# A change to a kernel

A Trainium2 kernel in Tile. Each change is traced through the code before it is run; then its result is given, and at the end why.

## The inputs

From the reference program:

~~~python
D_MODEL = 1024
BATCH = 1
SEQ = 256
DEPTH = 2
N_MIXERS = 2
N_GLA_LAYERS = (DEPTH + 1) // 2
N_ATTN_LAYERS = DEPTH // 2
GRID_W = 64
GLA_HEADS = 4
GLA_KEY_DIM = D_MODEL // 2
GLA_VAL_DIM = D_MODEL
GLA_DK = GLA_KEY_DIM // GLA_HEADS
GLA_DV = GLA_VAL_DIM // GLA_HEADS
GLA_GATE_RANK = 16
GLA_GATE_NORMALIZER = 16.0
GLA_CHUNK = 64
GLA_IN_DIM = 2 * GLA_KEY_DIM + 2 * GLA_VAL_DIM + 2 * GLA_GATE_RANK
ATTN_HEAD_DIM = 128
ATTN_Q_HEADS = D_MODEL // ATTN_HEAD_DIM
ATTN_KV_HEADS = 2
ATTN_GROUP = ATTN_Q_HEADS // ATTN_KV_HEADS
ATTN_QKV_DIM = (ATTN_Q_HEADS + 2 * ATTN_KV_HEADS) * ATTN_HEAD_DIM
QUERY_BLOCK = 128
ROPE_THETA = 10000.0
ROPE_PAIRS_PER_AXIS = ATTN_HEAD_DIM // 4
D_FF = 2816
CONV_WIDTH = 3
NORM_EPS = 1e-6
N_A = (DEPTH + 1) // 2
N_B = DEPTH // 2
WIDTH = 3 * D_MODEL // 2
LRU_HEADS = 12
LRU_BLOCK = WIDTH // LRU_HEADS
CONV_A = 4
CONV_B = 3
LRU_C = 8.0
_drawn_inputs = setup_inputs
def setup_inputs(seed=0):
    out = dict(first_inputs(seed))
    for name, value in second_inputs(seed + 1).items():
        if name != "x":
            out[name + "_2"] = value
    return out
def setup_inputs(seed=0):
    import zlib
    import numpy as np
    out = dict(_drawn_inputs(seed))
    spreads = {}
    factors = {'norm_mix': 3.498,
     'norm_ffn': 4.679,
     'gla_norm': 7.648,
     'attn_q_norm': 8.0,
     'attn_k_norm': 8.0,
     'ffn_b_conv': 4.774,
     'norm_g_2': 3.184,
     'a_conv_b_2': 9.587,
     'a_gate_b_2': 33.029,
     'final_g_2': 8.026}
    for name, (base, spread) in spreads.items():
        noise = np.random.default_rng([zlib.crc32(name.encode()), seed]).standard_normal(out[name].shape)
        drawn = base * np.exp(spread * noise) if base else spread * noise
        out[name] = __import__('jax').numpy.asarray(drawn.astype(out[name].dtype))
    for name, factor in factors.items():
        out[name] = (out[name] * factor).astype(out[name].dtype)
    return out
~~~

## The kernel

This version passes the check below. Parts that the changes do not touch are left out, as marked.

~~~python
import math
import concourse.bass as bass
import concourse.tile as tile
from concourse import mybir
from concourse._compat import with_exitstack
F32 = mybir.dt.float32
F32R = mybir.dt.float32r
I32 = mybir.dt.int32
AF = mybir.ActivationFunctionType
ALU = mybir.AluOpType
AX = mybir.AxisListType
P = 128
T = 256
DM = 1024
KD = DM // P
DFF = 2816
KF = DFF // P
WID = 1536
KW = WID // P
EPS = 1e-6
VQ = 4
def _plan():
    chunks = []
    def pairs(units):
        for i in range(0, len(units), 2):
            chunks.append(units[i:i + 2])
    def cols(w, lay, nk, c0, n, r0=0):
        return [(w, lay, r0, nk, c0 + P * f, P) for f in range(n)]
    def down(w, lay, nk):
        if nk == KD:
            pairs(cols(w, lay, nk, 0, KD))
        elif nk == KF:
            pairs([(w, lay, r * P, n, P * f, P) for f in range(KD) for r, n in ((0, 8), (8, 7), (15, 7))])
        else:
            parts = [(f, 0) for f in range(4)] + [(f, 6) for f in range(4)]
            parts += [(f, r) for f in range(4, KD) for r in (0, 6)]
            pairs([(w, lay, r * P, 6, P * f, P) for f, r in parts])
    def ffn(lay):
        for i in range(KF):
            chunks.append([("ffn_w_up", lay, 0, KD, P * i, P), ("ffn_w_up", lay, 0, KD, DFF + P * i, P)])
        down("ffn_w_down", lay, KF)
    g = "gla_w_in"
    chunks.append([(g, 0, 0, KD, 3072, 32)])
    qk = [cols(g, 0, KD, 512 * i + P * h, 1) for h in range(4) for i in range(2)]
    chunks.extend(qk[:2])
    for i in range(2, 8, 2):
        chunks.append(qk[i] + qk[i + 1])
    pairs(cols(g, 0, KD, 2048, 4))
    for h in range(4):
        chunks.append([(g, 0, 0, 4, 1024 + 256 * h, 256), (g, 0, 512, 4, 1024 + 256 * h, 256)])
    pairs(cols(g, 0, KD, 2560, 4))
    down("gla_w_out", 0, KD)
    ffn(0)
    a = "attn_w_qkv"
    pairs(cols(a, 0, KD, 1024, 2))
    pairs(cols(a, 0, KD, 0, VQ))
    chunks.append([(a, 0, 0, 4, 1280, 256), (a, 0, 512, 4, 1280, 256)])
    pairs(cols(a, 0, KD, P * VQ, 8 - VQ))
    down("attn_w_out", 0, KD)
    ffn(1)
    r = "a_w_in_2"
    gates = [[("a_gate_w_2", 0, 512 * i, 4, 0, 256)] for i in range(3)]
    gate = lambda j, n=1: cols(r, 0, KD, P * j, n)
    conv = lambda j: cols(r, 0, KD, WID + P * j, 2)
    pairs(conv(0) + conv(2) + conv(4))
    chunks.append(gates[0])
    pairs(conv(6) + conv(8))
    chunks.append(gates[1])
    pairs(conv(10) + gate(0))
    chunks.append(gates[2])
    pairs(gate(1, 11))
    down("a_w_out_2", 0, KW)
    s = "b_w_in_2"
    for j in range(KW):
        chunks.append([(s, 0, 0, KD, WID + P * j, P), (s, 0, 0, KD, 2 * WID + P * j, P)])
        chunks.append([(s, 0, 0, KD, P * j, P), (s, 0, 0, KD, 3 * WID + P * j, P)])
    down("b_w_out_2", 0, KW)
    return chunks
def _ncols(u):
    return u[3] * u[5]
_VEC = [
    ("norm_mix", 16), ("norm_ffn", 16), ("norm_g_2", 16), ("final_g_2", 8),
    ("gla_b_gate_f", 4), ("gla_b_gate_b", 4), ("gla_norm", 2),
    ("ffn_w_conv", 6 * 2 * KF), ("ffn_b_conv", 2 * 2 * KF),
    ("attn_q_norm", 1), ("attn_k_norm", 1),
    ("a_conv_w_2", 4 * KW), ("a_conv_b_2", KW), ("a_gate_b_2", 2 * KW), ("a_lambda_2", KW),
    ("b_conv_w_2", 3 * KW),
]
_VOFF = {}
# ... lines 90 to 93 left out
NV = _nv
@with_exitstack
def kernel_body(ctx, tc, xT, wall, vecs_d, trig_d, mask_d, gatew_d, out):
    nc = tc.nc
    V, A, PE = nc.vector, nc.scalar, nc.tensor
    NRAW, NS, LA = 5, 6, 5
    cpool = ctx.enter_context(tc.tile_pool(name="cpool", bufs=1))
    rawp = ctx.enter_context(tc.tile_pool(name="rawp", bufs=NRAW))
    splp = ctx.enter_context(tc.tile_pool(name="splp", bufs=NS))
    widep = ctx.enter_context(tc.tile_pool(name="widep", bufs=44))
    slab = ctx.enter_context(tc.tile_pool(name="slab", bufs=14))
    smallp = ctx.enter_context(tc.tile_pool(name="smallp", bufs=24))
    psp = ctx.enter_context(tc.tile_pool(name="psp", bufs=8, space=bass.MemoryType.PSUM))
    ctx.enter_context(tc.manual_schedule())
    cnt = [0]
    def nm(s):
        cnt[0] += 1
        return f"{s}_{cnt[0]}"
    def S(s, dt=F32):
        return slab.tile([P, T], dt, tag="s", name=nm(s))
    def W(s, dt=F32):
        return widep.tile([P, 2 * T], dt, tag="w", name=nm(s))
    def small(s):
        return smallp.tile([P, 16], F32, tag="sm", name=nm(s))
    def bank(s):
        return psp.tile([P, 512], F32, tag="b", name=nm(s))
    def ubank(s):
        return psp.tile([P, 512], F32, tag="b", name=nm(s))[:, 0:T]
    def f32(t):
        return t.bitcast(F32)
    def tt(o, a, b, op):
        V.tensor_tensor(o, a, b, op=op)
    def ts(o, i, s, op=ALU.mult):
        V.tensor_scalar(out=o, in0=i, scalar1=s, scalar2=None, op0=op)
    def stt(o, a, s, b, op0=ALU.mult, op1=ALU.mult):
        V.scalar_tensor_tensor(o, a, s, b, op0=op0, op1=op1)
    sets = [None]
    def act(o, i, f, **kw):
        A.activation(o, i, f, **kw)
        if f not in (AF.Copy, AF.Identity, AF.Square, AF.Abs, AF.Relu, AF.Exp, AF.Ln):
            sets[0] = f
    L, R = slice(0, T), slice(T, 2 * T)
    B0, B1 = slice(0, P), slice(P, T)
    def halves(t):
        return t if isinstance(t, tuple) else (t[:, L], t[:, R])
    def by2(t):
        return t.rearrange("p (b t) -> p b t", b=2)
    xin = cpool.tile([P, 8 + KD * T], F32, name="xin")
    xall = xin[:, 8:]
    x = [xall[:, k * T:(k + 1) * T] for k in range(KD)]
    vecs = cpool.tile([P, NV], F32, name="vecs")
    trig = cpool.tile([P, 512], F32, name="trig")
    mask = cpool.tile([P, P], I32, name="mask")
    ident = cpool.tile([P, P], F32, name="ident")
    ones = cpool.tile([P, P], F32, name="ones")
    cst = cpool.tile([P, 2], F32, name="cst")
    L8 = cpool.tile([P, 2 * KW], F32, name="L8")
    c_eps, c_one = (cst[:, i:i + 1] for i in range(2))
    def vec(name, i=0, n=1):
        o = _VOFF[name] + i
        return vecs[:, o:o + n]
# ... lines 155 to 158 left out
    for c, us in enumerate(chunks):
        o = 0
        offs.append(off)
        for u in us:
            units.append((c, o, _ncols(u), u))
            o += _ncols(u)
        off += P * o
    NU = len(units)
    raws = {}
    hl = {}
    st = dict(dma=0, hi=0, lo=0, cur=0)
    def emit_dma():
        c = st["dma"]
        if c >= len(chunks):
            return
        st["dma"] += 1
        n = sum(_ncols(u) for u in chunks[c])
        t = rawp.tile([P, 2048], F32, tag="raw", name=nm("raw"))
        nc.sync.dma_start(out=t[:, :n], in_=wall[offs[c]:offs[c] + P * n].rearrange("(p c) -> p c", p=P))
        raws[c] = t
    def emit_hi(on_dve=False):
        u = st["hi"]
        st["hi"] += 1
        c, o, n, w = units[u]
        if w[0] == "a_gate_w_2":
            hl[u] = [raws[c]]
            return
        hi = splp.tile([P, 1024], F32R, tag="hi", name=nm("hi"))
        if on_dve:
            V.tensor_copy(hi[:, :n], raws[c][:, o:o + n])
        else:
            act(hi[:, :n], raws[c][:, o:o + n], AF.Copy)
        hl[u] = [hi]
    def emit_lo():
        u = st["lo"]
        st["lo"] += 1
        c, o, n, w = units[u]
        if w[0] == "a_gate_w_2":
            return
        hi = hl[u][0]
        lo = splp.tile([P, 1024], F32R, tag="lo", name=nm("lo"))
        tt(lo[:, :n], raws[c][:, o:o + n], f32(hi)[:, :n], ALU.subtract)
        hl[u].append(lo)
        if u + 1 >= NU or units[u + 1][0] != c:
            raws.pop(c)
            emit_dma()
    tasks = []
    def at(step, fn, post=0):
        cnt[0] += 1
        tasks.append((step, post, cnt[0], fn))
    def run_tasks(step, post):
        while True:
            due = sorted(t for t in tasks if (t[0], t[1]) <= (step, post))
            if not due:
                return
            tasks.remove(due[0])
            due[0][3]()
    def split_to(uh, ul):
        while st["hi"] <= min(uh, NU - 1):
            emit_hi()
        while st["lo"] <= min(ul, NU - 1):
            emit_lo()
    def step(mms, n=1):
        u = st["cur"]
        split_to(u + n - 1, u + n - 1)
        mms([hl.pop(u + i) for i in range(n)])
        last = u + n - 1
        st["cur"] = last
        run_tasks(last, 0)
        la = min(LA, 2 + last)
        split_to(last + la, last + la - 1)
        run_tasks(last, 1)
        st["cur"] = last + 1
    def mm3(ps, wh, wl, xh, xl, first, last):
        PE.matmul(ps, lhsT=wh, rhs=xh, start=first, stop=False)
        PE.matmul(ps, lhsT=wh, rhs=xl, start=False, stop=False)
        PE.matmul(ps, lhsT=wl, rhs=xh, start=False, stop=last)
    def fmaj(a, k0=0, nk=KD, ps=None):
        n, _, m = units[st["cur"]][3][3:6]
        p = ubank("pu") if ps is None else ps
        here = st["cur"]
        def mm(w):
            h, l = w[0]
            for k in range(n):
                s = slice(k * m, (k + 1) * m)
                mm3(p[:m], h[:, s], l[:, s], *halves(a[k0 + k]), k0 + k == 0, k0 + k == nk - 1)
        step(mm)
        return p, here
    def fgroup(a, n, plan):
        ps = [ubank("pu") for _ in range(n)]
        def mm(w):
            for e in plan:
                if callable(e):
                    e()
                    continue
                i, k0, k1 = e
                h, l = w[i]
                for k in range(k0, k1):
                    s = slice(k * P, (k + 1) * P)
                    mm3(ps[i], h[:, s], l[:, s], *halves(a[k]), k == 0, k == KD - 1)
        step(mm, n)
        return ps, st["cur"] - 1
    def fpair(a):
        ps, s = fgroup(a, 2, [(0, 0, KD - 1), (1, 0, KD - 1), (0, KD - 1, KD), (1, KD - 1, KD)])
        return ps[0], ps[1], s
    def tmaj(a, half, ps):
        here = st["cur"]
        def mm(w):
            h, l = w[0]
            for k in range(4):
                kk = half * 4 + k
                xh, xl = halves(a[kk])
                for b in range(2):
                    s = slice(b * P, (b + 1) * P)
                    w = slice(k * T, (k + 1) * T)
                    PE.matmul(ps[b], lhsT=xh[:, s], rhs=h[:, w], start=(kk == 0), stop=False)
                    PE.matmul(ps[b], lhsT=xh[:, s], rhs=l[:, w], start=False, stop=False)
                    PE.matmul(ps[b], lhsT=xl[:, s], rhs=h[:, w], start=False, stop=(kk == KD - 1))
        step(mm)
        return here
    def lnexp():
        if sets[0] != "lnexp":
            A.preload_act_table_set("natural_log_exp_and_others")
            sets[0] = "lnexp"
    def split_hi(src, s):
        t = W(s, F32R)
        act(t[:, L], src, AF.Copy)
        return t
    def split_lo(t, src):
        tt(t[:, R], src, f32(t)[:, L], ALU.subtract)
    def token_sums(acc, ps, c0):
        for b in range(2):
            PE.matmul(ps[:, c0 + 2 * b:c0 + 2 * b + 2], lhsT=acc[:, b * P:(b + 1) * P], rhs=ones[:, 0:2],
                      start=True, stop=True)
    def diag(cols, on_act=True):
        dg = S("dg")
        for b in range(2):
            o = dg[:, b * P:(b + 1) * P]
            if on_act:
                act(o, ident, AF.Copy, scale=cols[b])
            else:
                ts(o, ident, cols[b])
        return dg
    def spread(dg, p):
        for b in range(2):
            s = slice(b * P, (b + 1) * P)
            PE.matmul(p[:, s], lhsT=ones, rhs=dg[:, s], start=True, stop=True)
    def inv_rms(sq, n):
        p = bank("pn")[:, L]
        PE.matmul(p, lhsT=ones, rhs=sq, start=True, stop=True)
        y, t = S("rb"), S("nt")
        act(y, p, AF.Ln, scale=1.0 / n)
        act(y, y, AF.Exp, scale=-0.5)
        act(t, y, AF.Square)
        return y, t, p, -0.5 / n
    def inv_rms_end(st3):
        y, t, p, m = st3
        stt(t, p, m, t)
        stt(y, t, 1.5, y, ALU.add, ALU.mult)
        return y
    class Norm:
        def __init__(self, wname, w0):
            self.w = lambda k: vec(wname, w0 + k)
            self.act = [None] * KD
            self.sq = {}
            self.acc = None
            self.rb = None
        def hi(self, k):
            t = W("xw", F32R)
            act(t[:, L], x[k], AF.Copy, scale=self.w(k))
            self.act[k] = t
        def lo(self, k):
            t = self.act[k]
            stt(t[:, R], x[k], self.w(k), f32(t)[:, L], ALU.mult, ALU.subtract)
        def square(self, k):
            self.sq[k] = S("sq")
            act(self.sq[k], x[k], AF.Square)
        def add(self, k):
            sq = self.sq.pop(k)
            if self.acc is None:
                self.acc = sq
            elif k == 1:
                stt(self.acc, self.acc, DM * EPS / P, sq, ALU.add, ALU.add)
            else:
                tt(self.acc, self.acc, sq, ALU.add)
        def stage1(self):
            self.st = inv_rms(self.acc, DM)
        def stage2(self):
            self.rb = inv_rms_end(self.st)
        def cols(self):
            p = bank("pc")
            for b in range(2):
                PE.matmul(p[:, 2 * b:2 * b + 2], lhsT=self.rb[:, b * P:(b + 1) * P], rhs=ident[:, 0:2],
                          start=True, stop=True)
            self.col = small("col")
            act(self.col[:, 0:2], p[:, 0:4:2], AF.Copy)
        def begin(self, s):
            at(s, self.stage1)
            at(s, self.stage2, 1)
    def residual(f, p, nxt, s):
        def now():
            tt(x[f], p[:, L], x[f], ALU.add)
            nxt.hi(f)
            nxt.square(f)
        def later():
            nxt.lo(f)
            nxt.add(f)
        if f == KD - 4:
            at(s, lnexp, 1)
        if f < KD - 1:
            at(s, now, 1)
            at(s + 1, later)
        else:
            now()
            later()
            nxt.begin(s + 1)
    def out_proj(a, nxt, plan=None):
        nk = len(a)
        if nk == KW:
            ps = []
            for f in range(4):
                ps.append(fmaj(a, 0, nk)[0])
            for f in range(4):
                _, s = fmaj(a, 6, nk, ps[f])
                residual(f, ps[f], nxt, s + 1)
            for f in range(4, KD):
                p, _ = fmaj(a, 0, nk)
                _, s = fmaj(a, 6, nk, p)
                residual(f, p, nxt, s if f == KD - 1 else s + 1)
        else:
            ps, s = fgroup(a, 3, plan)
            for f in range(3):
                residual(f, ps[f], nxt, s)
            for f in range(3, KD):
                p, s = fmaj(a)
                residual(f, p, nxt, s)
    def newton(y, m, n):
        t = small("t")
        tt(t[:, :n], y[:, :n], y[:, :n], ALU.mult)
        tt(t[:, :n], t[:, :n], m[:, :n], ALU.mult)
        stt(y[:, :n], t[:, :n], 1.5, y[:, :n], ALU.add, ALU.mult)
    V.memset(ones, 1.0)
    lnexp()
    nc.sync.dma_start(out=xin[:, :8 + 2 * T], in_=xT[:, :8 + 2 * T])
    emit_dma()
    nc.sync.dma_start(out=xin[:, 8 + 2 * T:8 + 5 * T], in_=xT[:, 8 + 2 * T:8 + 5 * T])
    nc.sync.dma_start(out=xin[:, 8 + 5 * T:], in_=xT[:, 8 + 5 * T:])
    emit_dma()
    emit_dma()
    emit_dma()
    nc.sync.dma_start(out=ident, in_=trig_d[:, 512:640])
    nc.sync.dma_start(out=vecs, in_=vecs_d)
    gw_raw = [W("gwraw") for _ in range(2)]
    for i in range(2):
        nc.sync.dma_start(out=gw_raw[i][:96], in_=gatew_d[:, i * 512:(i + 1) * 512])
    emit_dma()
    nc.sync.dma_start(out=mask, in_=mask_d)
# ... lines 416 to 436 left out
    sq = [W("sq2") for _ in range(4)]
# ... lines 438 to 442 left out
    n0.acc = S("acc")
# ... lines 444 to 446 left out
    SC = 1.0 / 16.0
    gw = [W("gw", F32R) for _ in range(2)]
    qn, kn, gv, az_, la_, ek_, AA, og, sil = {}, {}, {}, {}, {}, {}, {}, {}, {}
# ... lines 450 to 452 left out
    def gw_split():
        ts(nbias[:, 0:8], vec("gla_b_gate_f", 0, 8), -1.0)
        for i in range(2):
            act(gw[i][:96], gw_raw[i][:96], AF.Copy)
            tt(gw[i][64:96], gw_raw[i][64:96], f32(gw[i])[64:96], ALU.subtract)
# ... lines 458 to 464 left out
    def evac_q(h, p):
        t = S("qn")
        stt(t, p, 1.0 / math.sqrt(P), n0.rb)
        qn[h] = t
    def evac_k(h, p):
        t = S("kn")
        tt(t, p, n0.rb, ALU.mult)
        kn[h] = t
# ... lines 473 to 485 left out
    def logsig(h):
        az, la = az_[h], la_[h]
        act(az, az, AF.Exp, scale=-1.0)
        act(az, az, AF.Ln, bias=c_one)
# ... lines 490 to 503 left out
    def exps(h):
        D, F = la_.pop(h)
        eq, ek, E = W("eq"), W("ek"), small("E")
        act(eq, D, AF.Exp, scale=-SC)
        act(ek, D, AF.Exp, scale=SC)
        act(E[:, 0:4], F[:, 0:4], AF.Exp, scale=-SC)
        ek_[h] = (eq, ek, E)
    def decayed(h):
        eq, ek, E = ek_[h]
        for t, src in ((eq, qn.pop(h)), (ek, kn.pop(h))):
            t3 = by2(t)
            tt(t3, t3, src.rearrange("p (o t) -> p o t", o=1).to_broadcast([P, 2, T]), ALU.mult)
    def crossed_q(h):
        eq, ek, E = ek_[h]
        c = W("cr")
        ts(c[:, 128:256], eq[:, 128:256], E[:, 2:3])
        ts(c[:, 0:128], eq[:, 256:384], E[:, 1:2])
        ek_[h] = (eq, ek, E, c)
    def crossed_k(h):
        eq, ek, E, c = ek_[h]
        act(c[:, 256:384], ek[:, 0:128], AF.Copy, scale=E[:, 0:1])
        act(c[:, 384:512], ek[:, 384:512], AF.Copy, scale=E[:, 3:4])
        ek_[h] = (eq, ek, c)
# ... lines 527 to 529 left out
        p0, p1 = bank("at"), bank("at")
# ... lines 531 to 537 left out
    def att_evac(h):
        p0, p1 = AA[h]
        a = W("A")
        act(a[:, L], p0[:, L], AF.Copy)
        act(a[:, R], p1[:, L], AF.Copy)
        AA[h] = (p0, p1, a)
    def att_mask(h):
        p0, p1, a = AA[h]
        V.copy_predicated(out=a[:, 0:128], mask=mask, data=p0[:, 256:384])
        V.copy_predicated(out=a[:, 384:512], mask=mask, data=p1[:, 256:384])
        AA[h] = a
# ... lines 549 to 555 left out
        sq = W("osq")
        act(sq, p, AF.Square)
        og[h] = (p, sq)
    def o_add(h):
        o, sq = og[h]
        stt(sq[:, L], sq[:, L], T * EPS / P, sq[:, R], ALU.add, ALU.add)
    def o_norm_a(h):
        lnexp()
        o, sq = og[h]
        og[h] = (o, inv_rms(sq[:, L], T))
    def o_norm_b(h):
        o, st3 = og[h]
        og[h] = (o, inv_rms_end(st3))
    def o_scale(h):
        o, rb = og[h]
# ... lines 571 to 574 left out
        og[h] = t
    def evac_g(i, p):
        if i % 2 == 0:
            sil[i // 2] = W("g")
        tt(halves(sil[i // 2])[i % 2], p, n0.rb, ALU.mult)
    def silu_g(h):
        act(sil[h], sil[h], AF.Silu)
# ... lines 582 to 588 left out
        og[h] = (yh, yl)
    def o_lo(h):
        yh, yl = og.pop(h)
        tt(yl, sil.pop(h), f32(yh), ALU.subtract)
    def evac_v(h, ps, col, store):
        t = W("v")
        for b in range(2):
            act(t[:, b * T:(b + 1) * T], ps[b], AF.Copy, scale=col[:, b:b + 1])
        store[h] = t
    at(1, gw_split, 1)
    p, _ = fmaj(n0.act)
    t0, G1 = 4, 4
    at(t0 + 4, n0.cols)
    at(t0, lambda p=p: evac_r(p))
    for h in range(4):
        e = t0 + 1 + 2 * h
        at(e, lambda h=h: logits(h), 1)
        at(e, lambda h=h: logsig(h), 1)
# ... lines 607 to 619 left out
    def g_unit(i):
        p, s = fmaj(n0.act)
        at(s + 1, lambda: evac_g(i, p))
# ... lines 623 to 626 left out
        ps = [ubank("pv"), ubank("pv")]
# ... lines 628 to 645 left out
    def g_last():
        run_tasks(st["cur"] + 9, 1)
    out_proj(ya, nf, [(0, 0, G1), g_last, (1, 0, G1), (2, 0, G1), (0, G1, 8), (1, G1, 8), (2, G1, 8)])
    def conv_ffn(lay, nrm, nxt):
        NP = 16
        hn = [None] * KD
        aa = [None] * KF
        cs = {}
        tmp = {}
        def tap(j, i):
            return vec("ffn_w_conv", lay * 6 * KF + j * 2 * KF + i)
        def norm_a(k):
            t = S("hn")
            stt(t, x[k], nrm.w(k), nrm.rb)
            tmp[k] = t
        def norm_b(k):
            hn[k] = split_hi(tmp[k], "hn")
        def norm_c(k):
            split_lo(hn[k], tmp.pop(k))
        def center(i, ps, scaled):
            us = []
            for p in ps:
                if scaled:
                    us.append(p)
                else:
                    u = S("u")
                    tt(u, p, nrm.rb, ALU.mult)
                    us.append(u)
            c = W("c")
            for g in range(2):
                act(halves(c)[g], us[g], AF.Identity, scale=tap(1, i + g * KF),
                    bias=vec("ffn_b_conv", lay * 2 * KF + i + g * KF))
            cs[i] = (c, us)
        def taps(i):
            c, us = cs[i]
            cc = halves(c)
            for g in range(2):
                stt(cc[g][:, 1:T], us[g][:, 0:T - 1], tap(0, i + g * KF), cc[g][:, 1:T], ALU.mult, ALU.add)
            for g in range(2):
                stt(cc[g][:, 0:T - 1], us[g][:, 1:T], tap(2, i + g * KF), cc[g][:, 0:T - 1], ALU.mult, ALU.add)
            cs[i] = c
        def gate(i):
            c = cs[i]
            act(c[:, R], c[:, R], AF.Silu)
            tt(c[:, L], c[:, L], c[:, R], ALU.mult)
        def hi(i):
            aa[i] = split_hi(cs[i][:, L], "a")
        def lo(i):
            split_lo(aa[i], cs.pop(i)[:, L])
        s0 = st["cur"]
        for k in range(KD):
            at(s0 + 4 + k, lambda k=k: norm_a(k), 1)
            at(s0 + 5 + k, lambda k=k: norm_b(k))
            at(s0 + 5 + k, lambda k=k: norm_c(k), 1)
        for i in range(KF):
            scaled = 2 * i >= NP
            src = hn if scaled else nrm.act
            if i == 0:
                pv, pg, s = fpair(src)
            else:
                pv, _ = fmaj(src)
                pg, s = fmaj(src)
            d = max(s + 1, s0 + 4)
            at(d, lambda i=i, pv=pv, pg=pg, sc=scaled: center(i, (pv, pg), sc))
            at(d, lambda i=i: taps(i), 1)
            at(d + 1, lambda i=i: gate(i), 1)
            e = d + 2 if i < KF - 1 else d + 1
            at(e, lambda i=i: hi(i), 0 if i < KF - 1 else 1)
            at(e, lambda i=i: lo(i), 1)
        for f in range(KD):
            p, _ = fmaj(aa, 0, KF)
            fmaj(aa, 8, KF, p)
            _, s = fmaj(aa, 15, KF, p)
            residual(f, p, nxt, s if f == KD - 1 else s + 1)
    spt = {}
    def softplus(i):
        lam = vec("a_lambda_2", 0, KW)
        n = slice(0, KW)
        if i == 0:
            for k in "edszq":
                spt[k] = small("sp")[:, n]
            act(spt["e"], lam, AF.Abs)
            act(spt["e"], spt["e"], AF.Exp, scale=-1.0)
        e, d, s, z, q = (spt[k] for k in "edszq")
        if i == 1:
            ts(d, e, 2.0, ALU.add)
            V.memset(q, 1.0 / 17.0)
            V.reciprocal(d, d)
        elif i == 2:
            tt(s, e, d, ALU.mult)
            V.tensor_scalar(out=d, in0=lam, scalar1=-1.0, scalar2=0.0, op0=ALU.mult, op1=ALU.max)
            tt(z, s, s, ALU.mult)
        elif 3 <= i < 11:
            tt(q, q, z, ALU.mult)
            ts(q, q, 1.0 / (2 * (10 - i) + 1), ALU.add)
        elif i == 11:
            stt(q, q, 2.0, s)
            tt(q, q, d, ALU.add)
        elif i == 12:
            ts(L8[:, 0:KW], q, -8.0)
            ts(L8[:, KW:2 * KW], q, 8.0)
    na = Norm("norm_mix", 8)
# ... lines 748 to 756 left out
    ka, qa, va, fq, sc = {}, {}, {}, {}, {}
    ao = [None] * KD
    def rope(store, h, p, nme):
        c, s = halves(tabs[nme])
        sq, o, t = S("rsq"), S("ro"), S("rt")
        act(sq, p, AF.Square)
        tt(o, p, c, ALU.mult)
        tt(t[0:64], p[64:128], s[64:128], ALU.mult)
        tt(t[64:128], p[0:64], s[0:64], ALU.mult)
        tt(o, o, t, ALU.add)
        store[h] = (o, sq)
    def rinv_cols():
        t, rc = small("rc"), na.col[:, 0:2]
        stt(t[:, 0:2], rc, 1.0 / P, rc)
        ts(t[:, 4:6], rc, 1.0 / math.sqrt(P))
        stt(t[:, 2:4], rc, -0.5 / P, rc)
        qa["r"] = t
    def head_sums(sqs):
        p = bank("hs")
        for i, sq in enumerate(sqs):
            token_sums(sq, p, 4 * i)
        return p
    def cols_a(p, n):
# ... lines 780 to 784 left out
        return m, y
    def cols_b(my, n, scale):
        n2 = 2 * n
        m, y = my
# ... lines 789 to 794 left out
    def over(t, n):
        return t.rearrange("p (o b) -> p o b", o=1).to_broadcast([P, n, 2])
    def heads(t, n):
        return t.rearrange("p (h b) -> p h b", h=n)
    def k_cols_a():
        ka["c"] = cols_a(head_sums([ka[0][1], ka[1][1]]), 2)
    def k_cols_b():
        y = cols_b(ka.pop("c"), 2, na.col[:, 0:2])
        for h in range(2):
            ka[h] = [ka[h][0], diag([y[:, 2 * h:2 * h + 1], y[:, 2 * h + 1:2 * h + 2]], False)]
# ... lines 805 to 811 left out
    def q_sums(h):
        qa[h], sq = qa[h]
        fq[h] = head_sums([sq])
    def q_cols_a(h):
        fq[h] = cols_a(fq[h], 1)
    def q_cols_b(h):
        fq[h] = cols_b(fq[h], 1, qa["r"][:, 4:6])[:, 0:2]
    def scores(h):
        p = bank("sc")
        q = qa.pop(h)
        for b in range(2):
            PE.matmul(p[:, b * T:(b + 1) * T], lhsT=q[:, b * P:(b + 1) * P], rhs=ka[h // 4], start=True, stop=True)
        sc[h] = p
# ... lines 825 to 834 left out
        sc[h] = (e, sm, rs)
# ... lines 836 to 840 left out
        sc[h] = e
    def transp(h):
        e = sc[h]
        p = bank("tr")
        for kb in range(2):
            for qb in range(2):
                o = kb * T + qb * P
                PE.transpose(p[:, o:o + P], e[:, qb * T + kb * P:qb * T + (kb + 1) * P], ident)
        sc[h] = p
    def transp_evac(h):
        t = W("pt")
        act(t, sc[h], AF.Copy)
        sc[h] = t
    def pv(h):
        t = sc[h]
        g = h // 4
        p = bank("pv")
        for kb in range(2):
            PE.matmul(p[:, :T], lhsT=va[0][:, kb * T + g * P:kb * T + (g + 1) * P], rhs=t[:, kb * T:(kb + 1) * T],
                      start=(kb == 0), stop=(kb == 1))
        sc[h] = p
    def pv_evac(h):
        p = sc.pop(h)
        ao[h] = split_hi(p[:, L], "ao")
        split_lo(ao[h], p[:, L])
    s0 = st["cur"]
    p0, p1, s = fpair(na.act)
    for h, p in enumerate((p0, p1)):
        at(s, lambda h=h, p=p: rope(ka, h, p, "attn_k_norm"))
    at(s0 + 1, na.cols, 1)
    at(s0 + 2, rinv_cols)
    at(s0 + 3, k_cols_a)
    at(s0 + 3, k_cols_b, 1)
    at(s0 + 4, k_scale, 1)
    for h in range(8):
        if h == VQ:
            ps = [ubank("pv"), ubank("pv")]
            tmaj(na.act, 0, ps)
            s = tmaj(na.act, 1, ps)
            at(s + 1, lambda ps=ps: evac_v(0, ps, na.col, va))
        p, s = fmaj(na.act)
        b = max(s, s0 + 4 + h)
        at(s, lambda h=h, p=p: rope(qa, h, p, "attn_q_norm"), 1)
        at(b + 1, lambda h=h: q_sums(h))
# ... lines 885 to 890 left out
        at(b + 4, lambda h=h: transp_evac(h), 1)
        at(b + 5, lambda h=h: pv(h))
        at(b + 6, lambda h=h: pv_evac(h))
    slot = [s]
    def need(k):
        def run():
            while ao[k] is None:
                slot[0] += 1
                run_tasks(slot[0], 1)
        return run
    nf = Norm("norm_ffn", 8)
    plan3 = []
    for k in range(KD):
        plan3 += [need(k)] + [(i, k, k + 1) for i in range(3)]
    out_proj(ao, nf, plan3)
    nr = Norm("norm_g_2", 0)
    conv_ffn(1, nf, nr)
    xb, rx, ag, aq = {}, {}, {}, {}
    yr = [None] * KW
    def conv_center(j, ps):
        us = [S("xu") for _ in ps]
        for u, p in zip(us, ps):
            tt(u, p, nr.rb, ALU.mult)
        c = W("xb")
        for g in range(2):
            act(halves(c)[g], us[g], AF.Identity, scale=vec("a_conv_w_2", 3 * KW + j + g), bias=vec("a_conv_b_2", j + g))
        xb[j] = (c, us)
    def conv_taps(j):
        c, us = xb.pop(j)
        for i in range(3):
            s = 3 - i
            for g in range(2):
                o = halves(c)[g][:, s:T]
                stt(o, us[g][:, 0:T - s], vec("a_conv_w_2", i * KW + j + g), o, ALU.mult, ALU.add)
        for g in range(2):
            xb[j + g] = halves(c)[g]
        xb["w", j] = c
    def gates_unit(i):
        def mm(w):
            for jj in range(4):
                j = 4 * i + jj
                p = bank("gt")
                for d in range(2):
                    s = slice(jj * T + d * P, jj * T + (d + 1) * P)
                    PE.matmul(p[:, d * T:(d + 1) * T], lhsT=w[0][0][:, s], rhs=xb[j], start=True, stop=True)
                rx[j] = p
            raws.pop(units[here][0])
            emit_dma()
        here = st["cur"]
        step(mm)
        for q in range(2):
            at(here + 1 + q, lambda j=4 * i + 2 * q: gate_sig(j))
            at(here + 1 + q, lambda j=4 * i + 2 * q: gate_xi(j), 1)
# ... lines 944 to 950 left out
    def gate_xi(j):
        xi = rx[j][1]
        tt(xi, xi, xb.pop(("w", j)), ALU.mult)
        xb.pop(j), xb.pop(j + 1)
    def decay_a(j):
        r = rx[j][0]
        a, q = W("a"), W("a2")
# ... lines 958 to 962 left out
        aq[j] = (a, q)
    def decay_b(j):
        r = rx[j][0]
        a, q = aq[j]
        stt(r, q, 1.0, r, ALU.add, ALU.mult)
        aq[j] = a
    def mult_a(j):
        r = rx[j][0]
        act(r, r, AF.Sqrt)
    def mult_b(j):
        r, xi = rx[j]
        tt(xi, xi, r, ALU.mult)
    def scan_a(j):
        a, xi = aq.pop(j), rx[j][1]
        for g in range(2):
            V.tensor_tensor_scan(out=halves(xi)[g], data0=halves(a)[g], data1=halves(xi)[g], initial=0.0,
                                 op0=ALU.mult, op1=ALU.add)
    def evac_gate(j, p):
        if j % 2 == 0:
            ag[j] = W("gg")
        tt(halves(ag[j - j % 2])[j % 2], p, nr.rb, ALU.mult)
    def fin_a(j):
        act(ag[j], ag[j], AF.Silu)
    def fin_b(j):
        g = ag[j]
        tt(g, g, rx.pop(j)[1], ALU.mult)
        h, l = W("yh", F32R), W("yl", F32R)
        act(h, g, AF.Copy)
        for i in range(2):
            yr[j + i] = (halves(h)[i], halves(l)[i])
        aq[j] = (h, l)
    def fin_c(j):
        h, l = aq.pop(j)
        tt(l, ag.pop(j), f32(h), ALU.subtract)
    s0 = st["cur"]
    def xb_units(j):
        if j == 0:
            p0, p1, s = fpair(nr.act)
        else:
            p0, _ = fmaj(nr.act)
            p1, s = fmaj(nr.act)
        d = max(s + 1, s0 + 4)
        at(d, lambda: conv_center(j, (p0, p1)))
        at(d, lambda: conv_taps(j), 1)
    def gate_unit(j):
        p, s = fmaj(nr.act)
        at(max(s + 1, s0 + 4), lambda: evac_gate(j, p))
    def plan(first, fns, js, per, post=0):
        for i, j in enumerate(js):
            for fn in fns:
                at(s0 + first + i // per, lambda j=j, fn=fn: fn(j), post)
    for i, n in enumerate((8, 9, 13, 14, 17, 18)):
        plan(n, [decay_a], [2 * i], 1, 1)
        plan(n + 1, [decay_b], [2 * i], 1, 1)
    even = range(0, KW, 2)
    plan(19, [mult_a], even, 6, 1)
    plan(20, [mult_b, scan_a], even, 2)
    for i in range(6):
        n = min(21 + i, 27) if i < 5 else 27
        plan(n, [fin_a], [2 * i], 1, 0 if i < 4 else 1)
        plan(n, [fin_b], [2 * i], 1, 1)
        plan(n + 1, [fin_c], [2 * i], 1)
    for j in (0, 2, 4):
        xb_units(j)
    gates_unit(0)
    for j in (6, 8):
        xb_units(j)
    gates_unit(1)
    xb_units(10)
    gate_unit(0)
    gates_unit(2)
    for j in range(1, KW):
        gate_unit(j)
    ns = Norm("norm_g_2", 8)
    out_proj(yr, ns)
    ys = [None] * KW
    rb2 = {}
    sv = {}
    def square_rb():
        t = S("rb2")
        tt(t, ns.rb, ns.rb, ALU.mult)
        rb2[0] = t
    def s_cx(j, pc, px):
        t, c = S("cg"), S("cv")
        tt(t, pc, rb2[0], ALU.mult)
        tt(t, px, t, ALU.mult)
        w = lambda i: vec("b_conv_w_2", i * KW + j)
        act(c, t, AF.Copy, scale=w(2))
        for i in range(2):
            s = 2 - i
            stt(c[:, s:T], t[:, 0:T - s], w(i), c[:, s:T], ALU.mult, ALU.add)
        sv[j] = c
    def s_bg(j, pb, pg):
        g = S("sg")
        tt(g, pg, ns.rb, ALU.mult)
        act(g, g, AF.Silu)
        c = sv[j]
        tt(c, pb, c, ALU.mult)
        tt(c, c, ns.rb, ALU.mult)
        sv[j] = (c, g)
    def s_mul(j):
        c, g = sv[j]
        tt(c, c, g, ALU.mult)
        ys[j] = split_hi(c, "ys")
    def s_lo(j):
        c, g = sv.pop(j)
        split_lo(ys[j], c)
    s0 = st["cur"]
    at(s0 + 4, square_rb)
    for j in range(KW):
        if j == 0:
            pc, px, s = fpair(ns.act)
        else:
            pc, _ = fmaj(ns.act)
            px, s = fmaj(ns.act)
        at(max(s + 1, s0 + 4), lambda j=j, pc=pc, px=px: s_cx(j, pc, px))
        pb, _ = fmaj(ns.act)
        pg, s = fmaj(ns.act)
        at(s + 1, lambda j=j, pb=pb, pg=pg: s_bg(j, pb, pg))
        at(s + 1, lambda j=j: s_mul(j), 1)
        at(s + 2, lambda j=j: s_lo(j))
    og = [W("xg") for _ in range(KD // 2)]
    class Last(Norm):
        def hi(self, k):
            act(halves(og[k // 2])[k % 2], x[k], AF.Copy, scale=self.w(k))
        def lo(self, k):
            pass
        def begin(self, s):
            pass
    nl = Last("final_g_2", 0)
    out_proj(ys, nl)
    nl.stage1()
    nl.stage2()
    for f in range(KD // 2):
        o3 = by2(og[f])
        tt(o3, o3, nl.rb.rearrange("p (o t) -> p o t", o=1).to_broadcast([P, 2, T]), ALU.mult)
        (nc.sync if f % 2 else nc.scalar).dma_start(
            out=out[2 * f * P:(2 * f + 2) * P, :].rearrange("(b p) t -> p b t", p=P), in_=o3)
def kernel(**inputs):
    import numpy as np
    import concourse.bacc as bacc
    from concourse.bass_utils import run_bass_kernel_spmd
    a = {k: np.asarray(v) for k, v in inputs.items()}
    f32 = np.float32
    def block(u):
        w, lay, r0, nk, c0, wd = u
        m = a[w][lay]
        m = m.reshape(-1, m.shape[-1])[r0:r0 + nk * P, c0:c0 + wd]
        return m.reshape(nk, P, wd).transpose(1, 0, 2).reshape(P, nk * wd)
    wall = np.concatenate([np.concatenate([block(u) for u in us], axis=1).ravel() for us in _plan()])
    vecs = np.empty((P, NV), f32)
    for name, n in _VEC:
        vecs[:, _VOFF[name]:_VOFF[name] + n] = a[name].reshape(n, P).T
    xT = a["x"][0].T.reshape(KD, P, T).transpose(1, 0, 2).reshape(P, KD * T)
    xT = np.concatenate([vecs[:, :8], xT], axis=1)
    gf, gb = a["gla_w_gate_up_f"][0], a["gla_w_gate_up_b"][0]
    blk = np.zeros((32, 1024), f32)
    blk[0:16, 0:512] = gf
    blk[16:32, 512:1024] = gb
    gatew = np.tile(blk, (3, 1))
    tok = np.arange(T)
    inv = (f32(10000.0) ** (-np.arange(32, dtype=f32) / f32(32))).astype(f32)
    ang = np.concatenate([(tok // 64).astype(f32)[:, None] * inv, (tok % 64).astype(f32)[:, None] * inv], axis=1).T
    trig = np.empty((P, 640), f32)
    trig[0:64, 0:T] = np.cos(ang)
    trig[64:128, 0:T] = np.cos(ang)
    trig[0:64, T:2 * T] = np.sin(ang)
    trig[64:128, T:2 * T] = -np.sin(ang)
    trig[:, 512:640] = np.eye(P, dtype=f32)
    mask = np.triu(np.ones((P, P), np.int32))
    arrays = {}
    args = []
    nc = bacc.Bacc("TRN2", target_bir_lowering=False, num_devices=1)
    for name, arr in (("xT", xT), ("wall", wall), ("vecs", vecs), ("trig", trig), ("mask", mask), ("gatew", gatew)):
        arr = np.ascontiguousarray(arr)
        arrays[f"in_{name}_dram"] = arr
        args.append(nc.dram_tensor(f"in_{name}_dram", arr.shape, mybir.dt.from_np(arr.dtype), kind="ExternalInput").ap())
    args.append(nc.dram_tensor("out_0_dram", (DM, T), F32, kind="ExternalOutput").ap())
    with tile.TileContext(nc) as tc:
        kernel_body(tc, *args)
    r = run_bass_kernel_spmd(nc, [arrays], core_ids=[0])
    got = r.results[0]["out_0_dram"]
    return np.ascontiguousarray(got.T).reshape(1, T, DM)
~~~

## The check

Each version is built for the chip and then run in the instruction-level simulator with its race detector on. The run must end, and the outputs must be finite and agree with the reference within bounds. A version can fail by a data race, a semaphore race, a deadlock, NaN or inf, wrong values, a read of memory that it has not written, or a refusal by the build. The simulator fills memory that was never written with NaN and refuses most reads of bytes that still belong to an earlier tile. Tile gives a tile its slot at its first write; tiles of one tag take their slots in the order in which the code first writes them, while other ready work may be reordered; a deadlock over slots is found when the kernel is built. The race detector takes semaphore waits and drains, with what follows from them, as order. Queue order serves between TensorE's matmuls and transposes, except in the row-tile case below; on another engine it does not order a compute instruction's write after an earlier compute instruction's read, whatever the distance. It also counts as data races, when nothing orders them, two engines on one PSUM bank and 32-partition quadrant, reads included; two matmuls from different row tiles of one tiling mode into one bank and quadrant; and two Pool instructions in which different Q7 cores both read or both write the same 16 partitions, the cores being counted from each operand's start partition. A wait on an engine's compute instruction covers its earlier compute instructions. Most reads of SBUF or PSUM bytes last written under another tensor's name are refused, padding included.

## Change 1, to the kernel above

~~~diff
--- before.py
+++ after.py
@@ -19,6 +19,8 @@
 KW = WID // P
 EPS = 1e-6
 VQ = 4
+NG = 2
+HF = [5, 4]
 def _plan():
     chunks = []
     def pairs(units):
@@ -26,14 +28,14 @@
             chunks.append(units[i:i + 2])
     def cols(w, lay, nk, c0, n, r0=0):
         return [(w, lay, r0, nk, c0 + P * f, P) for f in range(n)]
-    def down(w, lay, nk):
+    def down(w, lay, nk, first=0):
         if nk == KD:
             pairs(cols(w, lay, nk, 0, KD))
         elif nk == KF:
             pairs([(w, lay, r * P, n, P * f, P) for f in range(KD) for r, n in ((0, 8), (8, 7), (15, 7))])
         else:
-            parts = [(f, 0) for f in range(4)] + [(f, 6) for f in range(4)]
-            parts += [(f, r) for f in range(4, KD) for r in (0, 6)]
+            parts = [(f, 0) for f in range(first)] + [(f, 6) for f in range(first)]
+            parts += [(f, r) for f in range(first, KD) for r in (0, 6)]
             pairs([(w, lay, r * P, 6, P * f, P) for f, r in parts])
     def ffn(lay):
         for i in range(KF):
@@ -66,15 +68,15 @@
     chunks.append(gates[0])
     pairs(conv(6) + conv(8))
     chunks.append(gates[1])
-    pairs(conv(10) + gate(0))
+    pairs(conv(10) + gate(0, NG))
     chunks.append(gates[2])
-    pairs(gate(1, 11))
-    down("a_w_out_2", 0, KW)
+    pairs(gate(NG, KW - NG))
+    down("a_w_out_2", 0, KW, HF[0])
     s = "b_w_in_2"
     for j in range(KW):
         chunks.append([(s, 0, 0, KD, WID + P * j, P), (s, 0, 0, KD, 2 * WID + P * j, P)])
         chunks.append([(s, 0, 0, KD, P * j, P), (s, 0, 0, KD, 3 * WID + P * j, P)])
-    down("b_w_out_2", 0, KW)
+    down("b_w_out_2", 0, KW, HF[1])
     return chunks
 def _ncols(u):
     return u[3] * u[5]
@@ -176,6 +178,8 @@
         t = rawp.tile([P, 2048], F32, tag="raw", name=nm("raw"))
         nc.sync.dma_start(out=t[:, :n], in_=wall[offs[c]:offs[c] + P * n].rearrange("(p c) -> p c", p=P))
         raws[c] = t
+    def parts(u, n):
+        return [slice(0, n // 2), slice(n // 2, n)] if u == 1 else [slice(0, n)]
     def emit_hi(on_dve=False):
         u = st["hi"]
         st["hi"] += 1
@@ -187,7 +191,8 @@
         if on_dve:
             V.tensor_copy(hi[:, :n], raws[c][:, o:o + n])
         else:
-            act(hi[:, :n], raws[c][:, o:o + n], AF.Copy)
+            for s in parts(u, n):
+                act(hi[:, s], raws[c][:, o + s.start:o + s.stop], AF.Copy)
         hl[u] = [hi]
     def emit_lo():
         u = st["lo"]
@@ -197,7 +202,8 @@
             return
         hi = hl[u][0]
         lo = splp.tile([P, 1024], F32R, tag="lo", name=nm("lo"))
-        tt(lo[:, :n], raws[c][:, o:o + n], f32(hi)[:, :n], ALU.subtract)
+        for s in parts(u, n):
+            tt(lo[:, s], raws[c][:, o + s.start:o + s.stop], f32(hi)[:, s], ALU.subtract)
         hl[u].append(lo)
         if u + 1 >= NU or units[u + 1][0] != c:
             raws.pop(c)
@@ -258,9 +264,15 @@
                     mm3(ps[i], h[:, s], l[:, s], *halves(a[k]), k == 0, k == KD - 1)
         step(mm, n)
         return ps, st["cur"] - 1
-    def fpair(a):
-        ps, s = fgroup(a, 2, [(0, 0, KD - 1), (1, 0, KD - 1), (0, KD - 1, KD), (1, KD - 1, KD)])
-        return ps[0], ps[1], s
+    def fpair(a, first=False):
+        if first:
+            p, _ = fgroup(a, 2, [(0, 0, KD - 1), (1, 0, KD - 1), (0, KD - 1, KD), (1, KD - 1, KD)])
+            p = tuple(p)
+        else:
+            p = bank("pu")
+            fmaj(a, ps=p[:, L])
+            fmaj(a, ps=p[:, R])
+        return p, st["cur"] - 1
     def tmaj(a, half, ps):
         here = st["cur"]
         def mm(w):
@@ -299,13 +311,23 @@
             else:
                 ts(o, ident, cols[b])
         return dg
+    def scaled_by(p, rb):
+        u = W("u")
+        if isinstance(p, tuple):
+            for o, i in zip(halves(u), p):
+                tt(o, i, rb, ALU.mult)
+            return u
+        tt(by2(u), by2(p), rb.rearrange("p (o t) -> p o t", o=1).to_broadcast([P, 2, T]), ALU.mult)
+        return u
     def spread(dg, p):
         for b in range(2):
             s = slice(b * P, (b + 1) * P)
             PE.matmul(p[:, s], lhsT=ones, rhs=dg[:, s], start=True, stop=True)
     def inv_rms(sq, n):
         p = bank("pn")[:, L]
-        PE.matmul(p, lhsT=ones, rhs=sq, start=True, stop=True)
+        sq = sq if isinstance(sq, list) else [sq]
+        for i, t in enumerate(sq):
+            PE.matmul(p, lhsT=ones, rhs=t, start=(i == 0), stop=(i == len(sq) - 1))
         y, t = S("rb"), S("nt")
         act(y, p, AF.Ln, scale=1.0 / n)
         act(y, y, AF.Exp, scale=-0.5)
@@ -323,6 +345,7 @@
             self.sq = {}
             self.acc = None
             self.rb = None
+            self.final = False
         def hi(self, k):
             t = W("xw", F32R)
             act(t[:, L], x[k], AF.Copy, scale=self.w(k))
@@ -357,41 +380,47 @@
             at(s, self.stage2, 1)
     def residual(f, p, nxt, s):
         def now():
-            tt(x[f], p[:, L], x[f], ALU.add)
+            tt(x[f], p, x[f], ALU.add)
             nxt.hi(f)
             nxt.square(f)
         def later():
             nxt.lo(f)
             nxt.add(f)
+        def last():
+            tt(x[f], p, x[f], ALU.add)
+            nxt.square(f)
+            nxt.stage1()
+            nxt.hi(f)
+            nxt.stage2()
         if f == KD - 4:
             at(s, lnexp, 1)
         if f < KD - 1:
-            at(s, now, 1)
+            at(s, now)
             at(s + 1, later)
+        elif nxt.final:
+            at(s, last)
         else:
-            now()
-            later()
+            at(s, now)
+            at(s, later)
             nxt.begin(s + 1)
     def out_proj(a, nxt, plan=None):
         nk = len(a)
         if nk == KW:
-            ps = []
-            for f in range(4):
-                ps.append(fmaj(a, 0, nk)[0])
-            for f in range(4):
-                _, s = fmaj(a, 6, nk, ps[f])
-                residual(f, ps[f], nxt, s + 1)
-            for f in range(4, KD):
-                p, _ = fmaj(a, 0, nk)
-                _, s = fmaj(a, 6, nk, p)
-                residual(f, p, nxt, s if f == KD - 1 else s + 1)
+            ps = [fmaj(a, 0, nk)[0] for f in range(plan)]
+            for f in range(KD):
+                p = ps[f] if f < plan else ubank("pu")
+                if f >= plan:
+                    fmaj(a, 0, nk, p)
+                residual(f, p, nxt, st["cur"])
+                fmaj(a, 6, nk, p)
         else:
             ps, s = fgroup(a, 3, plan)
             for f in range(3):
                 residual(f, ps[f], nxt, s)
             for f in range(3, KD):
-                p, s = fmaj(a)
-                residual(f, p, nxt, s)
+                p = ubank("pu")
+                residual(f, p, nxt, st["cur"])
+                fmaj(a, ps=p)
     def newton(y, m, n):
         t = small("t")
         tt(t[:, :n], y[:, :n], y[:, :n], ALU.mult)
@@ -662,27 +691,31 @@
             hn[k] = split_hi(tmp[k], "hn")
         def norm_c(k):
             split_lo(hn[k], tmp.pop(k))
-        def center(i, ps, scaled):
-            us = []
-            for p in ps:
-                if scaled:
-                    us.append(p)
-                else:
-                    u = S("u")
-                    tt(u, p, nrm.rb, ALU.mult)
-                    us.append(u)
+        def center(i, p, scaled):
+            us = p
+            if not scaled:
+                us = scaled_by(p, nrm.rb)
             c = W("c")
             for g in range(2):
-                act(halves(c)[g], us[g], AF.Identity, scale=tap(1, i + g * KF),
+                act(halves(c)[g], halves(us)[g], AF.Identity, scale=tap(1, i + g * KF),
                     bias=vec("ffn_b_conv", lay * 2 * KF + i + g * KF))
-            cs[i] = (c, us)
+            d = None
+            if i < 0:
+                d = W("d")
+                for g in range(2):
+                    act(halves(d)[g][:, 0:T - 1], halves(us)[g][:, 1:T], AF.Copy, scale=tap(2, i + g * KF))
+            cs[i] = (c, us, d)
         def taps(i):
-            c, us = cs[i]
-            cc = halves(c)
+            c, us, d = cs[i]
+            cc, us = halves(c), halves(us)
             for g in range(2):
                 stt(cc[g][:, 1:T], us[g][:, 0:T - 1], tap(0, i + g * KF), cc[g][:, 1:T], ALU.mult, ALU.add)
-            for g in range(2):
-                stt(cc[g][:, 0:T - 1], us[g][:, 1:T], tap(2, i + g * KF), cc[g][:, 0:T - 1], ALU.mult, ALU.add)
+            if d is None:
+                for g in range(2):
+                    stt(cc[g][:, 0:T - 1], us[g][:, 1:T], tap(2, i + g * KF), cc[g][:, 0:T - 1], ALU.mult, ALU.add)
+            else:
+                o = by2(c)[:, :, 0:T - 1]
+                tt(o, o, by2(d)[:, :, 0:T - 1], ALU.add)
             cs[i] = c
         def gate(i):
             c = cs[i]
@@ -694,19 +727,16 @@
             split_lo(aa[i], cs.pop(i)[:, L])
         s0 = st["cur"]
         for k in range(KD):
-            at(s0 + 4 + k, lambda k=k: norm_a(k), 1)
-            at(s0 + 5 + k, lambda k=k: norm_b(k))
-            at(s0 + 5 + k, lambda k=k: norm_c(k), 1)
+            e = s0 + 4 + 4 * k // 4
+            at(e, lambda k=k: norm_a(k), 1)
+            at(e + 1, lambda k=k: norm_b(k))
+            at(e + 1, lambda k=k: norm_c(k), 1)
         for i in range(KF):
             scaled = 2 * i >= NP
             src = hn if scaled else nrm.act
-            if i == 0:
-                pv, pg, s = fpair(src)
-            else:
-                pv, _ = fmaj(src)
-                pg, s = fmaj(src)
+            p, s = fpair(src, i == 0)
             d = max(s + 1, s0 + 4)
-            at(d, lambda i=i, pv=pv, pg=pg, sc=scaled: center(i, (pv, pg), sc))
+            at(d, lambda i=i, p=p, sc=scaled: center(i, p, sc))
             at(d, lambda i=i: taps(i), 1)
             at(d + 1, lambda i=i: gate(i), 1)
             e = d + 2 if i < KF - 1 else d + 1
@@ -715,8 +745,8 @@
         for f in range(KD):
             p, _ = fmaj(aa, 0, KF)
             fmaj(aa, 8, KF, p)
-            _, s = fmaj(aa, 15, KF, p)
-            residual(f, p, nxt, s if f == KD - 1 else s + 1)
+            residual(f, p, nxt, st["cur"])
+            fmaj(aa, 15, KF, p)
     spt = {}
     def softplus(i):
         lam = vec("a_lambda_2", 0, KW)
@@ -864,8 +894,8 @@
         ao[h] = split_hi(p[:, L], "ao")
         split_lo(ao[h], p[:, L])
     s0 = st["cur"]
-    p0, p1, s = fpair(na.act)
-    for h, p in enumerate((p0, p1)):
+    p, s = fpair(na.act, True)
+    for h, p in enumerate(halves(p)):
         at(s, lambda h=h, p=p: rope(ka, h, p, "attn_k_norm"))
     at(s0 + 1, na.cols, 1)
     at(s0 + 2, rinv_cols)
@@ -907,10 +937,8 @@
     conv_ffn(1, nf, nr)
     xb, rx, ag, aq = {}, {}, {}, {}
     yr = [None] * KW
-    def conv_center(j, ps):
-        us = [S("xu") for _ in ps]
-        for u, p in zip(us, ps):
-            tt(u, p, nr.rb, ALU.mult)
+    def conv_center(j, p):
+        us = halves(scaled_by(p, nr.rb))
         c = W("xb")
         for g in range(2):
             act(halves(c)[g], us[g], AF.Identity, scale=vec("a_conv_w_2", 3 * KW + j + g), bias=vec("a_conv_b_2", j + g))
@@ -996,32 +1024,27 @@
         tt(l, ag.pop(j), f32(h), ALU.subtract)
     s0 = st["cur"]
     def xb_units(j):
-        if j == 0:
-            p0, p1, s = fpair(nr.act)
-        else:
-            p0, _ = fmaj(nr.act)
-            p1, s = fmaj(nr.act)
+        p, s = fpair(nr.act, j == 0)
         d = max(s + 1, s0 + 4)
-        at(d, lambda: conv_center(j, (p0, p1)))
+        at(d, lambda: conv_center(j, p))
         at(d, lambda: conv_taps(j), 1)
     def gate_unit(j):
         p, s = fmaj(nr.act)
         at(max(s + 1, s0 + 4), lambda: evac_gate(j, p))
-    def plan(first, fns, js, per, post=0):
-        for i, j in enumerate(js):
-            for fn in fns:
-                at(s0 + first + i // per, lambda j=j, fn=fn: fn(j), post)
-    for i, n in enumerate((8, 9, 13, 14, 17, 18)):
-        plan(n, [decay_a], [2 * i], 1, 1)
-        plan(n + 1, [decay_b], [2 * i], 1, 1)
-    even = range(0, KW, 2)
-    plan(19, [mult_a], even, 6, 1)
-    plan(20, [mult_b, scan_a], even, 2)
+    def plan(half, fn, j):
+        at(s0 + half // 2, lambda: fn(j), half % 2)
     for i in range(6):
-        n = min(21 + i, 27) if i < 5 else 27
-        plan(n, [fin_a], [2 * i], 1, 0 if i < 4 else 1)
-        plan(n, [fin_b], [2 * i], 1, 1)
-        plan(n + 1, [fin_c], [2 * i], 1)
+        plan([28, 30, 29, 29, 37, 37][i], decay_a, 2 * i)
+        plan([28, 30, 29, 29, 37, 37][i] + 1, decay_b, 2 * i)
+    for i in range(6):
+        plan([32, 31, 31, 31, 41, 41][i], mult_a, 2 * i)
+    for i in range(6):
+        plan([33, 33, 35, 35, 43, 43][i], mult_b, 2 * i)
+        plan([33, 33, 35, 35, 43, 43][i], scan_a, 2 * i)
+    for i in range(6):
+        plan([43, 43, 46, 50, 55, 55][i], fin_a, 2 * i)
+        plan([43, 43, 46, 50, 55, 55][i] + 1, fin_b, 2 * i)
+        plan([43, 43, 46, 50, 55, 55][i] + 1 + 2, fin_c, 2 * i)
     for j in (0, 2, 4):
         xb_units(j)
     gates_unit(0)
@@ -1029,12 +1052,13 @@
         xb_units(j)
     gates_unit(1)
     xb_units(10)
-    gate_unit(0)
+    for j in range(NG):
+        gate_unit(j)
     gates_unit(2)
-    for j in range(1, KW):
+    for j in range(NG, KW):
         gate_unit(j)
     ns = Norm("norm_g_2", 8)
-    out_proj(yr, ns)
+    out_proj(yr, ns, HF[0])
     ys = [None] * KW
     rb2 = {}
     sv = {}
@@ -1070,11 +1094,8 @@
     s0 = st["cur"]
     at(s0 + 4, square_rb)
     for j in range(KW):
-        if j == 0:
-            pc, px, s = fpair(ns.act)
-        else:
-            pc, _ = fmaj(ns.act)
-            px, s = fmaj(ns.act)
+        p, s = fpair(ns.act, j == 0)
+        pc, px = halves(p)
         at(max(s + 1, s0 + 4), lambda j=j, pc=pc, px=px: s_cx(j, pc, px))
         pb, _ = fmaj(ns.act)
         pg, s = fmaj(ns.act)
@@ -1087,17 +1108,16 @@
             act(halves(og[k // 2])[k % 2], x[k], AF.Copy, scale=self.w(k))
         def lo(self, k):
             pass
-        def begin(self, s):
-            pass
+        def stage1(self):
+            self.st = inv_rms([self.acc, self.sq.pop(KD - 1)], DM)
     nl = Last("final_g_2", 0)
-    out_proj(ys, nl)
-    nl.stage1()
-    nl.stage2()
-    for f in range(KD // 2):
-        o3 = by2(og[f])
-        tt(o3, o3, nl.rb.rearrange("p (o t) -> p o t", o=1).to_broadcast([P, 2, T]), ALU.mult)
-        (nc.sync if f % 2 else nc.scalar).dma_start(
-            out=out[2 * f * P:(2 * f + 2) * P, :].rearrange("(b p) t -> p b t", p=P), in_=o3)
+    nl.final = True
+    out_proj(ys, nl, HF[1])
+    for i, (f, n) in enumerate(((0, 1), (1, 1), (2, 2), (4, 2), (6, 2))):
+        o = og[f // 2][:, (f % 2) * T:(f % 2 + n) * T].rearrange("p (o t) -> p o t", o=n)
+        tt(o, o, nl.rb.rearrange("p (o t) -> p o t", o=1).to_broadcast([P, n, T]), ALU.mult)
+        (nc.sync if i % 2 else nc.scalar).dma_start(
+            out=out[f * P:(f + n) * P, :].rearrange("(b p) t -> p b t", p=P), in_=o)
 def kernel(**inputs):
     import numpy as np
     import concourse.bacc as bacc
~~~

### Trace

1. Hunks in order.
 - Constants `NG = 2`, `HF = [5, 4]`; `down` takes `first`; the `_plan` order of gate units and of the two 1536-wide down projections changes (wall layout, chunks, tag `raw`).
 - `parts` splits the hi/lo conversion of unit 1 (tags `hi`, `lo`).
 - `fpair` gets `first`; otherwise both products share one bank (tag `b`).
 - `scaled_by` writes a W tile (tag `w`) in place of two S tiles.
 - `inv_rms` accepts a list.
 - `Norm.final`; `residual` takes the sliced `p`, is registered before the last `fmaj`, and gets a `last` path.
 - `out_proj` is reordered.
 - `conv_ffn`: `center`, `taps`, norm steps, pairs, down.
 - The attention K pair and `conv_center` use the new forms.
 - The recurrent schedule is given in half steps.
 - `gate_unit` order, S-block pairs, `Last`, and the output stores change.

2. Do the weights still match their consumers? Recurrent units by offset from `s0`: xb 0/2/4 are 0..5, gates 6, xb 6 and 8 are 7..10, gates 11, xb10 is 12,13, `gate_unit(0..1)` 14,15, gates 16, gates 2..11 are 17..26. `_plan` gives `conv(10) + gate(0, NG)` as two chunks of two, then `gates[2]`, then ten units. Same order. Down with 5: plan has (0..4, r=0), (0..4, r=6), then f=5,6,7 with r=0,6. `out_proj` runs five `fmaj(a, 0, nk)`, then for f<5 only `fmaj(a, 6, nk, p)`, for f≥5 both. That is 16 units, matched. With 4, the old order. `kernel` builds `wall` from the same `_plan()`, so offsets agree.

3. Raw window around unit 16: after unit 15 the hi lookahead reaches 20, so it needs the gate chunk and chunks (17,18), (19,20). Five raws may be outstanding and only the gate chunk is held until its matmul. `raws[c]` exists for each.

4. Unit 1 has n=1024: slices 0:512 and 512:1024, read at `o + s.start`. Both halves of hi are written before lo reads them. Covered completely.

5. Shared bank in `fpair`: L runs k=0..7 with start at k=0 and stop at k=7, then R begins with start=True. The Trainium skill (PSUM page) says `first_mm` clears the bits of the whole bank in the quadrants, not the data. Is L still accumulating then? No: its eight products were all issued in the preceding step, and R is the next unit. Matmuls complete in program order. L keeps its sums. Does anyone read the bank between the halves? `d = max(s + 1, s0 + 4)` with `s = st["cur"] - 1`, the R unit, so the first reader comes later in code, and Tile orders accesses to one bank.

6. Operands of `scaled_by`: `by2(p)` [128,2,256] in PSUM, `rb` broadcast in SBUF, output SBUF fp32. One PSUM input, legal. In the tuple case two instructions fill L and R of `u`. In scaled mode `us = p`, `halves(us)` slices the bank; `taps` has one PSUM input and one SBUF input. ACT in `center` and DVE in `taps` on one bank are dependent through `c` as well, but only half by half. `d` is None always (`i < 0` never holds).

7. `residual` now registered with s = the cur of the coming last unit. In `step`, `mms` precedes `run_tasks(last, 0)`, so `now` is written after the stop matmul. First trip in fgroup: s is the group's last unit; those tasks run at unit s+1, in order now 0,1,2, then later 0,1,2, then now 3. `add(0)` precedes `add(1)`, so the EPS term enters once. Last trip, f=7: `now` and `later` at the same (step, post), ordered by count; `later(6)` is at s6+1, no later than that. `begin(s+1)` puts stage1 at the next `s0`, stage2 at its post; readers of `rb` start at s0+4. `g_last` and `need` run before these tasks are registered, so they cannot pull them forward.

8. FFN down: with d the step after the last pair, aa[21] is set at d+1 post 1 and unit d+2 (k 15..21) reads it. Norm timing: `4 * k // 4` is k, unchanged; hn[7] at s0+12, first used at unit s0+16.

9. Recurrent half steps (step, post). decay_a: j=0 14p0, 2 15p0, 4 and 6 14p1, 8 and 10 18p1. gate_sig runs at 7, 8, 12, 13, 17, 18 post 0, so `r` exists. decay_b: 14p1, 15p1, 15p0, 15p0, 19p0, 19p0. mult_a: 16p0, 15p1, 15p1, 15p1, 20p1, 20p1. For j=2, decay_b and mult_a both sit at 15p1; is the square root taken first? decay_b is registered in the earlier loop, with a smaller count, so it is written first. mult_b and scan_a: 16p1, 16p1, 17p1, 17p1, 21p1, 21p1, each pair in registered order. gate_xi(10) at 18p1 is earlier.

10. fin_a: 21p1, 21p1, 23p0, 25p0, 27p1, 27p1. evac_gate: j=0,1 at 15,16, j≥2 at 16+j. fin_a(4) at 23 needs 21; fin_a(6) at 25 needs 23; fin_a(10) at 27p1 needs evac_gate(11) at 27p0. All present. fin_b: 22, 22, 23p1, 25p1, 28, 28; fin_c at 23, 23, 24p1, 26p1, 29, 29. Down units 27..31 read yr[0..5], lo done at 24p1. Unit 32 reads yr[6..11], lo done at 29. `aq[j]` was popped by scan_a before fin_b sets it again.

11. gates_unit(1) at 11 needs xb 4..7: taps at 6 and 9. gates_unit(2) at 16 needs 8..11: 11 and 14. Satisfied.

12. Slots. PSUM: gates plus one pending bank is 5; down with 5 held banks plus a pending gate bank is 6, of 8. W around step 15: 8 xw, at most 8 r/xi (inferred from `rx[j]` uses; `gate_sig` and `decay_a` are partly left out and not guessed further), 8 a/q, 2 c, u, 1 ag: 28 of 44. Steps 25..29: 8 xw, 6 xi, 6 ag, 12 yh/yl: 32. FFN tail: 22 aa, 8 hn, about 4 c: 34. Slab use falls. No cycle appears.

13. `Last`: at f=7 of ys, `later(6)` ran at the previous unit, so `acc` holds 0..6 with EPS; `square(7)` then `inv_rms([self.acc, self.sq.pop(KD - 1)])`: start on the first, stop on the second. `hi(7)` fills og[3] before the output multiply. `final` is set before `out_proj`. The task at s = last unit runs in that unit's `step`.

14. Stores: f=0,1 single rows blocks, 2,4,6 double: 8 blocks covered once. Slices: (1,1) takes og[0][:, 256:512] as [128,1,256], the DRAM side [128:256] gives [p,1,t]. Shapes agree.

15. S block: `halves(p)` yields tuple parts for j=0, bank slices otherwise. s_cx(0) and s_bg(0) are both at s0+4, ordered square_rb, s_cx, s_bg by count.

16. Weighing: no fault was found in the printed lines. The riskiest new access is the second start=True in a shared bank, closed by L's stop before R begins and by `d = max(s + 1, ...)`. The tightest reorder is decay_b/mult_a of j=2, closed by the task count. The left-out bodies carry the remaining doubt. The forecast is a pass.

Verdict before the run: it passes the check (chance of passing: 88 in 100).

### Result

The version passed the check.

## Why change 1 passed

A near version read memory that it had not written, or went out of bounds:

~~~text
RuntimeError: Attempt to read data for sbuf tensor ys_2234_10518 (id: 1290) accessed memory that's potentially conflicting with
  - xw_1594_7060 (line 117, id: 896)
~~~

From that version to this one:

~~~diff
--- before.py
+++ after.py
@@ -21,5 +21,5 @@
 VQ = 4
 NG = 2
-HF = [6, 0]
+HF = [5, 4]
 def _plan():
     chunks = []
~~~

The easiest place to break was the start of the last block's down projection. The last `ys` tile is finished in pieces: `s_mul` runs at `(s + 1, 1)` and writes the L half, and `at(s + 2, lambda j=j: s_lo(j))` writes R. In `step`, `mms(...)` comes before `run_tasks(last, 0)`, so the matmuls of unit `s + 2` are written ahead of `s_lo(11)`.

`out_proj(ys, nl, HF[1])` decides which unit first reads `ys[6..11]`. With `HF[1]` at 4, units `s + 1` to `s + 4` are the `fmaj(a, 0, nk)` calls, which read `ys[0..5]`. The first `fmaj(a, 6, nk, p)` is unit `s + 5`, three units after `s_lo(11)`.

With `HF = [6, 0]` no such units come first. Unit `s + 1` takes r=0 of f=0 and unit `s + 2` takes r=6, so it reads `ys[11]` while its R half is unwritten. The slot's earlier owner is an `xw` tile, and the message names exactly a `ys` read that conflicts with `xw_1594_7060`. The message gives no index, but `s_lo(10)` is already at `s - 2`, so only `ys[11]` is unfinished at that read.

The rule comes from the check: most reads of bytes that still belong to an earlier tile are refused. The 6 in `HF[0]` concerns `yr`, not `ys`. The old kernel was protected by its fixed four leading parts.

On a chip. No chip run of this version is shown, and a pass in the simulator leaves that open.

The trace in hindsight. The right outcome was reached, but the near version's fault was only partly covered. Step 2 matched units to weights and step 10 checked `yr` against its down units. No step timed `s_lo(11)`, at `s + 2`, against the first read of `ys[6..11]`, at `s + 5`; step 15 stopped at the j=0 order.

Step 1 is false in saying that the order of both 1536-wide down projections changes: with `HF[1]` at 4 the parts of `b_w_out_2` keep the old order, as step 2 says.

Step 7 is false in "readers of `rb` start at s0+4": `at(s0 + 1, na.cols, 1)` reads `self.rb` at `(s0 + 1, 1)`. That is still after `stage2` at `(s0, 1)`.

Step 12's r/xi count was inferred from `rx[j]` uses, with `gate_sig` and `decay_a` partly left out. The pass settles that the build found no slot deadlock, and that the shared bank in `fpair` gives values within bounds in the simulator.

To carry over. When a change sets how many first-half units lead a split down projection, compare the unit that first reads the last tile's low half with the task step that writes it, remembering that `step` issues a unit's matmuls before that unit's tasks.
